# A change to a kernel

A Trainium2 kernel in raw Bass. Each change is traced through the code before it is run; then its result is given, and at the end why.

## The inputs

From the reference program:

~~~python
D_MODEL = 1024
BATCH = 1
SEQ = 256
DEPTH = 2
HEAD_DIM = 64
GROUP_W = D_MODEL // 4
MIX_W = 4 * GROUP_W
DIFF_HEADS = GROUP_W // HEAD_DIM
DIFF_QK_DIM = HEAD_DIM // 2
CONV_W = GROUP_W
CONV_KERNEL = 31
GMLP_HEADS = GROUP_W // HEAD_DIM
GMLP_W = GROUP_W
CHUNK = 128
FOX_HEADS = GROUP_W // HEAD_DIM
FOX_W = GROUP_W
D_FF = ((8 * D_MODEL // 3 + 127) // 128) * 128
Q_BLOCK = 128
N_MOD = 9
EPS = 1e-6
NEG_INF = -1e30
DIFF_Q0 = 0
DIFF_K0 = DIFF_Q0 + DIFF_HEADS * 2 * DIFF_QK_DIM
DIFF_V0 = DIFF_K0 + DIFF_HEADS * 2 * DIFF_QK_DIM
CONV0 = DIFF_V0 + DIFF_HEADS * HEAD_DIM
GMLP0 = CONV0 + 2 * CONV_W
FOX_Q0 = GMLP0 + 2 * GMLP_W
FOX_K0 = FOX_Q0 + FOX_W
FOX_V0 = FOX_K0 + FOX_W
FOX_F0 = FOX_V0 + FOX_W
IN_COLS = FOX_F0 + FOX_HEADS
DIL_GROUPS = ((128, 1), (512, 4), (2048, 16))
HEADS_PER_DIL_GROUP = 4
N_HEADS_A = HEADS_PER_DIL_GROUP * len(DIL_GROUPS)
N_HEADS_B = 6
N_HEADS_C = 6
N_HEADS = N_HEADS_A + N_HEADS_B + N_HEADS_C
MIX_WIDTH = N_HEADS * HEAD_DIM
def setup_inputs(seed=0):
    out = dict(first_inputs(seed))
    for name, value in second_inputs(seed + 1).items():
        if name != "x":
            out[name + "_2"] = value
    return out
def setup_inputs(seed=0):
    import zlib
    import numpy as np
    out = dict(_drawn_inputs(seed))
    spreads = {}
    factors = {'diff_qk_g': 7.763,
     'diff_out_g': 5.028,
     'conv_b': 7.022,
     'conv_norm_g': 5.49,
     'conv_norm_b': 8.0,
     'gmlp_norm_g': 8.0,
     'gmlp_norm_b': 8.0,
     'gmlp_bs': 3.074,
     'fox_qk_g': 8.0}
    for name, (base, spread) in spreads.items():
        noise = np.random.default_rng([zlib.crc32(name.encode()), seed]).standard_normal(out[name].shape)
        drawn = base * np.exp(spread * noise) if base else spread * noise
        out[name] = jnp.asarray(drawn.astype(out[name].dtype))
    for name, factor in factors.items():
        out[name] = (out[name] * factor).astype(out[name].dtype)
    return out
~~~

## The kernel

This version passes the check below. Parts that the changes do not touch are left out, as marked.

~~~python
from contextlib import ExitStack
import math
import numpy as np
import concourse.bass as bass
from concourse import mybir
F32 = mybir.dt.float32
F32R = mybir.dt.float32r
ALU = mybir.AluOpType
ACT = mybir.ActivationFunctionType
AX = mybir.AxisListType
P = 128
D = 1024
S = 256
L = 2
KT = D // P
# ... lines 16 to 19 left out
NEG = -1e30
# ... lines 21 to 25 left out
SCW = 384
CONV_K = 31
MIXW2 = 24 * 64
R_ADA_B, R_NORM_G, R_CONV_B, R_CONV_G, R_CONV_NB = 0, 72, 96, 98, 100
# ... lines 30 to 39 left out
def constant_tables():
    at, parts = {}, []
    def put(name, a):
        at[name] = sum(p.shape[1] for p in parts)
        parts.append(np.asarray(a, np.float32).reshape(P, -1))
# ... lines 45 to 51 left out
    rot = np.zeros((P, P))
# ... lines 53 to 61 left out
    cos, sin = np.ones((P, S)), np.zeros((P, S))
    for base in (0, 64):
        for half in (0, 8):
# ... lines 65 to 73 left out
    put("window0", by_query(lambda d: (d >= 0) & (d <= 128)))
    put("window1", by_query(lambda d: (d >= 0) & (d % 4 == 0)))
    put("window2", by_query(lambda d: (d >= 0) & (d % 16 == 0)))
    k, q = np.arange(S)[:, None], np.arange(S)[None, :]
# ... lines 78 to 84 stand in the diff
    put("cum_row", r[:, None] == 32 * np.arange(4)[None, :])
    put("one_row", r[:, None] == 32 * np.arange(4)[None, :] + 1)
    put("neg_cum_rows", -(r[:, None] % 32 == 1).astype(np.float32))
    put("one_rows", r[:, None] % 32 == 0)
    init = [0.8 - 0.6 * math.exp(-0.3 * l) for l in range(L)]
    put("lam_init", np.tile([[x, 1 - x] for x in init], (P, 1, 1)).reshape(P, 2 * L))
# ... lines 91 to 99 left out
        self.part, self.layer, self.count = "pre", None, {}
    def layers(self, block):
        for layer in range(L):
# ... lines 103 to 105 left out
        self.layer = None
# ... lines 107 to 109 left out
        self.part, self.count = part, {}
# ... lines 111 to 113 left out
    def step(self, mark=None, sem=None, by=1):
        s = sem or self.own
        self.count[s.name] = self.count.get(s.name, 0) + by
        if mark:
            self.plan.marks[self.part, mark] = (s.name, self.part, self.count[s.name])
        return by
# ... lines 120 to 125 left out
    def at(self, mark=None):
        if mark is None:
            return self._value(self.own.name, self.part, self.count.get(self.own.name, 0))
        if not self.old.marks:
            return 1
        for part in PARTS[PARTS.index(self.part)::-1]:
            if (part, mark) in self.old.marks:
                return self._value(*self.old.marks[part, mark])
        raise KeyError(mark)
    def _chunks(self, phase, n, one, two):
        layer = self.layer or 0
# ... lines 137 to 139 left out
    def freed(self, phase, i, before=False):
# ... lines 141 to 148 left out
TWO = {"z2": 32, "y": 4, "wo": 4, "up": 16, "dn": 16}
# ... lines 150 to 157 left out
FF_PARTS = ((0, 6), (6, 6), (12, 5), (17, 5))
DN_PARTS = ((0, 8), (8, 8), (16, 8), (24, 8))
assert sum(n for _, n in FF_PARTS) == FT
# ... lines 161 to 178 left out
def ada_sums(layer, c):
    return ADA_CHUNKS * layer + c - 1
Z_UNITS = (("ca", (0, 1), 768, False), ("cg", (2, 3), 1024, False), ("dq", (4,), 0, False), ("dk", (5,), 256, False),
# ... lines 182 to 189 stand in the diff
    return (SPLIT_START[phase] + i) % 2
def k_tiles(phase, i):
    if phase in ("f1out", "f2out"):
# ... lines 193 to 205 left out
        self.name, self.kind, self.maps, self.out_tile, self.half = name, kind, maps, out_tile, half
# ... lines 207 to 209 left out
HEADS_TWO = [Head(f"a{j}", "soft", [(4 * g + j, (4 * g + j) // 2, (4 * g + j) // 2, f"window{g}") for g in range(3)],
# ... lines 211 to 215 left out
ARENA = 20480 + 2 * 6 * SCW
def lag(heads, j):
    return 1 if len(heads[j].maps) == 3 else 2
STEPS_AFTER = 3
# ... lines 220 to 231 stand in the diff
    for u, h in enumerate(heads):
# ... lines 233 to 240 stand in the diff
            kind, size = ("four banks", 4) if h.kind == "diff" else ("two banks", 2)
            h.sb = [take(kind, size, f"max {h.name} {m}") for m in range(len(h.maps))]
            h.tp = [take("tp", SLOTS, f"turned {h.name} {min(m, turned - 1)}") for m in range(len(h.maps))]
            h.pb = [take("pb", 2, f"copied {h.name} {m}") for m in range(turned)]
# ... lines 245 to 252 left out
def build(nc, dram, out, at, old):
    plan = Plan()
    with ExitStack() as ctx:
        def sb(name, *shape, dtype=F32):
            return ctx.enter_context(nc.sbuf_tensor(name, [P, *shape], dtype))
        def sem(name):
            return ctx.enter_context(nc.semaphore(name))
        bank = ctx.enter_context(nc.psum_tensor("bank", [P, 8, 512], F32))
# ... lines 261 to 267 left out
        const = sb("const", n_const)
        mod = sb("mod", MOD_TILES)
        der = sb("der", 64)
        cond = sb("cond", KT)
# ... lines 272 to 277 stand in the diff
            assert start + int(np.prod(dims)) <= ARENA
            return nc.alloc_sbuf_tensor_at(name, [P, *dims], dtype=F32R, offset=arena_at + 4 * start)
        def view(start, *dims):
            n = int(np.prod(dims))
            assert start + n <= ARENA
            v = arena[:, start:start + n]
            names = " ".join(f"d{i}" for i in range(len(dims)))
            if len(dims) == 1:
                return v
            return v.rearrange(f"p ({names}) -> p {names}", **{f"d{i}": d for i, d in enumerate(dims[1:], 1)})
# ... lines 288 to 312 left out
        q2 = view(0, 24, S)
        k2 = view(6144, 12, S)
        v2 = view(9216, 2, MIXW2)
        gates = view(12288, 24, S)
        o2 = view(18432, KT, S)
# ... lines 318 to 324 stand in the diff
        ident, ones = tab("ident"), tab("ones")
        norm_total, norm_rstd = bank[:, 4, 0:S], bank[:, 4, S:2 * S]
        normed = bank[:, 5:7, 0:S]
        eps = tab("eps", 1)
        tensor_done, scalar_done = sem("tensor_done"), sem("scalar_done")
        vector_done, pool_done = sem("vector_done"), sem("pool_done")
        weights_used = sem("weights_used")
# ... lines 332 to 339 left out
        x_in, tables_in, rows_in = sem("x_in"), sem("tables_in"), sem("rows_in")
        params_in, stored = sem("params_in"), sem("stored")
# ... lines 342 to 348 stand in the diff
        n_rows_total = L * (4 + 1 + 5 + 1 + 1) + 3
        n_params = [0]
# ... lines 351 to 353 left out
        def _(sp):
# ... lines 355 to 360 left out
            def ada_fill(layer, c):
                n = ada_sums(layer, c)
                if (layer, c) == (0, ADA_FIRST):
                    sp.wait_ge(ada_reduced, 3)
                elif (layer, c) == (0, ADA_FIRST + 1):
                    sp.wait_ge(tensor_done, eng.at("first ada 1"))
                else:
                    sp.wait_ge(ada_summed, n - 1)
                sp.sem_inc(passed[2], 1)
# ... lines 370 to 433 left out
            def split(phase, i):
                r, q = slot_of(phase, i), split_slot(phase, i)
                for half, done in enumerate((weights_split, weights_free[r])):
                    k0, n = halves(phase, i)[half]
                    ks = slice(half * 4, half * 4 + n)
                    pool.wait_ge(weights_rounded, eng.split_chunk(phase, i) * 2 + half + 1)
                    pool.tensor_tensor(w_lo[:, q, ks], ring[:, r, k0:k0 + n], w_hi[:, q, ks], ALU.subtract) \
                        .then_inc(done, 1)
# ... lines 442 to 451 left out
        def _(pe):
# ... lines 453 to 456 left out
            pe.sem_inc(weights_used, eng.step(None, weights_used, 4))
            def turn(dst, src, mark=None):
                n = src.shape[0]
                i = pe.transpose(dst, src, ident[0:n, 0:n])
                if mark:
                    i.then_inc(tensor_done, eng.step(mark))
            def terms(out, w, w_lo, x, x_lo, token_major, start, stop):
                for i, (a, b) in enumerate(((w, x), (w, x_lo), (w_lo, x))):
                    if token_major:
                        a, b = b, a
                    last = mm(out, a, b, start=start and i == 0, stop=stop and i == 2)
                return last
            def half_ready(phase, i, half):
                if half == 0:
# ... lines 471 to 477 stand in the diff
                    return (slice(0, 256), slice(c * P, (c + 1) * P)) if token_major \
                        else (slice(c * P, (c + 1) * P), slice(0, S))
# ... lines 480 to 485 stand in the diff
                        for c, k in steps:
                            ws, xs = cols(c)
                            kx, kw = k_tiles(phase, i)[0] + k0 + k, half * 4 + k
                            if first and c == 0:
                                pe.wait_ge(vector_done, eng.at(f"split {first} {kx}"))
                            last = terms(outs[c], w_hi[:, q, kw, ws], w_lo[:, q, kw, ws], hn[:, kx, xs],
                                         hn_lo[:, kx, xs], token_major, kx == 0 and c == 0, kx == KT - 1 and c == 1)
                        last.then_inc(weights_used, eng.step(f"used {phase} {i}" if half else
                                                             f"half used {phase} {i}", weights_used))
            def out_product(phase, chunks, x, outs, done, free, last_x):
                total = sum(k_tiles(phase, i)[1] for i in chunks)
                for i in chunks:
# ... lines 498 to 500 left out
                    for half, (k0, n) in enumerate(halves(phase, i)):
                        half_ready(phase, i, half)
                        for c in range(2):
                            if i == chunks[0] and half == 0:
                                for by, mark in free[c:c + 1]:
                                    pe.wait_ge(by, eng.at(mark))
# ... lines 507 to 575 left out
            last.then_inc(tensor_done, eng.step("first ada 1"))
# ... lines 577 to 579 left out
            def ffn(s, layer):
                for p in range(PAIRS):
                    for r in range(2):
                        b = bank[:, 2 * (p % 2) + r].rearrange("p (c s) -> p c s", c=2)
                        free = ((silu_done, f"{s} hi {p - 2}") if r else (parts_done, f"{s} gated {p - 2}"),)
                        product(s + "in", (2 * p + r,), (b[:, 0], b[:, 1]), first=s if p == r == 0 else None,
                                free=free if p >= 2 else ())
# ... lines 587 to 589 left out
                for g in range(4):
# ... lines 591 to 593 left out
                                if g >= 2 else ((parts_done, f"{s} gated {PAIRS - 2}"),) if g == 0 else (),
                                f"{s} gated {PAIRS - 1}" if g == 0 else None)
# ... lines 596 to 610 stand in the diff
                            qq = slice(0, P) if c0 == 0 else slice(P, S)
                            last = mm(b[:, c0:c1], q[:, qi, qq], k[:, ki, 0:n], start=True, stop=not fox)
                            if fox:
                                last = mm(b[:, c0:c1], fa[:, qi, qq], fb[:, 0:n], start=False, stop=True)
                    last.then_inc(tensor_done, eng.step(f"scores {hd.name} {m}"))
            def turned(hd, q, k, tile):
                if hd.kind == "stick":
# ... lines 618 to 629 stand in the diff
                pe.wait_ge(vector_done, eng.at(f"scaled {hd.name}"))
                for m in range(len(hd.pb)):
                    pb, free = hd.pb[m]
# ... lines 633 to 639 stand in the diff
                    pe.wait_ge(vector_done, eng.at(evacuated))
                b = bank[:, 6 + hd.pair % 2].rearrange("p (a s) -> p a s", a=2)[:, hd.half]
                n = len(hd.ps)
                for m in range(n):
                    pe.wait_ge(scalar_done, eng.at(f"copied {hd.name} {m}"))
# ... lines 645 to 647 left out
                    last = mm(b[:, P:S], v[:, 1, vt * P:(vt + 1) * P], p_[:, S:SCW], start=False, stop=(m == n - 1))
                last.then_inc(tensor_done, eng.step(f"out {hd.name}"))
            def attention(heads, q_of, tile, tt, filler):
                for i in range(len(heads) + STEPS_AFTER):
# ... lines 652 to 657 stand in the diff
                    for j, hd in enumerate(heads):
                        if j + lag(heads, j) + 1 == i:
                            outputs(hd, q_of(hd)[2], tt,
                                    f"heads {heads[0].name} {hd.pair - 2}" if hd.pair >= 2 else None)
            for layer in eng.layers("one"):
# ... lines 663 to 713 left out
                def between(i):
                    if i == 0:
                        pe.wait_ge(vector_done, eng.at("mixed out"))
                    if i == 5:
                        pe.wait_ge(vector_done, eng.at("max d3 1"))
                        for j in range(2):
                            last = mm(bank[:, 0, 0:S], ones, cv[:, j, :], start=(j == 0), stop=(j == 1))
                        last.then_inc(tensor_done, eng.step("conv mean"))
                    if i == 6:
                        pe.wait_ge(scalar_done, eng.at("conv squares"))
                        for j in range(2):
                            last = mm(bank[:, 1, 0:S], ones, cg[:, j, :], start=(j == 0), stop=(j == 1))
                        last.then_inc(tensor_done, eng.step("conv var"))
                    if i == 8:
                        pe.wait_ge(vector_done, eng.at("conv centred"))
                        group_sum("od", "group64", 0)
                attention(HEADS_ONE, lambda hd: (qd, kd, vd) if hd.kind == "diff" else (qf, kf, vf),
                          tile1, turned1, between)
                pe.wait_ge(vector_done, eng.at("heads d0 3"))
                pe.wait_ge(vector_done, eng.at("od normed"))
                pe.wait_ge(scalar_done, eng.at("conv done"))
                for i in range(4):
                    plain_product("o", (i,), mix, (bank[:, 2 * (i % 2), 0:S], bank[:, 2 * (i % 2) + 1, 0:S]), f"o {i}",
                                  free=((vector_done, f"h o {2 * i - 4}"), (vector_done, f"h o {2 * i - 3}"))
                                  if i >= 2 else ())
                norm_sum("f2")
# ... lines 740 to 777 stand in the diff
                    pe.wait_ge(weights_in[s], eng.arrived("y", i))
                    if i == 0:
                        pe.wait_ge(scalar_done, eng.at("z2 out 29"))
# ... lines 781 to 786 stand in the diff
                                last = mm(b[:, c], ring[:, s, k0 + k, c * P:(c + 1) * P], o2[:, k0 + k, :],
                                          start=(k == 0), stop=(k == nk - 1))
                        if br == 1:
                            last.then_inc(tensor_done, eng.step(f"y {i}"))
                    last.then_inc(weights_free[s], 1)
# ... lines 792 to 797 left out
                for i in range(16):
                    b = bank[:, i % 4].rearrange("p (c s) -> p c s", c=2)
                    product("up", (i,), (b[:, 0], b[:, 1]), first=None if i else "up",
                            free=((parts_done, f"up split {i - 4}"),) if i >= 4 else ())
# ... lines 802 to 816 left out
        def _(act):
# ... lines 818 to 877 left out
            def round_to(phase, n):
                for i in range(ahead[0], n + 1):
                    round_chunk(phase, i)
                ahead[0] = max(ahead[0], n + 1)
# ... lines 882 to 928 left out
            def exps(hd, tile):
                st = stat[:, hd.u % 4]
                if hd.kind == "stick":
                    t = tile[:, hd.tp[0][0]]
                    act.wait_ge(tensor_done, eng.at(f"scores {hd.name} 0"))
                    if hd.tp[0][1]:
                        act.wait_ge(done_by(hd.tp[0][1]), eng.at(hd.tp[0][1]))
                    f(t, bank[:, hd.sb[0][0], 0:SCW], ACT.Abs).then_inc(scalar_done, eng.step())
                    act.wait_ge(scalar_done, eng.at())
                    f(t, t, ACT.Exp, scale=-1.0).then_inc(scalar_done, eng.step())
# ... lines 939 to 941 left out
                act.wait_ge(vector_done, eng.at(f"neg {hd.name}"))
                scale = 32 ** -0.5 if hd.kind == "diff" else 1.0
                n = len(hd.maps)
                for m in range(n):
                    b = 6 + (2 * m if hd.kind == "diff" else 0)
                    for j, (c0, c1) in enumerate(((0, P), (P, SCW))):
                        t = tile[:, hd.tp[m][0], c0:c1]
                        f(t, t, ACT.Exp, bias=st[:, b + j:b + j + 1], scale=scale,
                          accum_out=st[:, 10 + 2 * m + j:11 + 2 * m + j]) \
# ... lines 951 to 973 stand in the diff
                    after(i)
            for layer in eng.layers("one"):
# ... lines 976 to 987 left out
                act.wait_ge(weights_used, eng.at("used z 3"))
# ... lines 989 to 1031 left out
                def between(i):
# ... lines 1033 to 1035 left out
                    if i == 6:
# ... lines 1037 to 1040 left out
                        f(rstd[:], rstd[:], ACT.Exp, scale=-0.5).then_inc(scalar_done, eng.step("conv rstd"))
                    if i == 7:
                        act.wait_ge(vector_done, eng.at("heads d0 1"))
                        f(qs[:, 0], od[:].rearrange("p a s -> p (a s)"), ACT.Square) \
                            .then_inc(scalar_done, eng.step("od squares"))
                    if i == 8:
# ... lines 1047 to 1049 left out
                        for j in range(2):
                            f(mix[:, 2 + j, :], cd[:, j, :], ACT.Silu,
                              bias=par[:, R_CONV_NB + j:R_CONV_NB + j + 1],
                              scale=par[:, R_CONV_G + j:R_CONV_G + j + 1]) \
                                .then_inc(scalar_done, eng.step("conv done" if j else None))
# ... lines 1055 to 1057 left out
                norm("f2", 48)
                ffn("f2")
            for layer in eng.layers("two"):
# ... lines 1061 to 1108 stand in the diff
                ahead[0] = 0
                round_to("up", 1)
                norm("up")
                for i in range(16):
                    act.wait_ge(weights_used, eng.at(f"used up {i}"))
# ... lines 1114 to 1134 left out
        def _(dve):
# ... lines 1136 to 1213 left out
            def ffn(s, gate_at, layer):
# ... lines 1215 to 1233 left out
                for g in range(4):
# ... lines 1235 to 1237 left out
                    for c in range(2):
# ... lines 1239 to 1242 left out
                        else:
                            dve.wait_ge(weights_used, eng.at(f"used {s}out {4 * g + 3}"))
# ... lines 1245 to 1247 left out
            def maxima(hd, tile):
                st = stat[:, hd.u % 4]
                if hd.kind == "stick":
                    t, sp_ = tile[:, hd.tp[0][0]], tile[:, hd.tp[1][0]]
                    if hd.tp[1][1]:
# ... lines 1253 to 1261 stand in the diff
                    dve.sem_inc(passed[1], 1)
                    for j, (c0, c1) in enumerate(((0, P), (P, SCW))):
                        dve.tensor_tensor_reduce(
# ... lines 1265 to 1271 left out
                elif len(hd.maps) == 1:
                    i = ts(st[:, 6:8], st[:, 0:2], -1.0, None, ALU.mult)
                else:
                    i = dve.tensor_reduce(st[:, 6:8], st[:, 0:6].rearrange("p (m j) -> p j m", j=2), AX.X, ALU.max,
# ... lines 1276 to 1287 stand in the diff
                    dve.tensor_reduce(st[:, 8:10], st[:, 10:16].rearrange("p (m j) -> p j m", j=2),
                                      AX.X, ALU.add).then_inc(vector_done, eng.step())
# ... lines 1290 to 1293 left out
                if hd.kind == "diff":
                    ts(st[:, 12:14], st[:, 12:14], small[:, 4:5], None, ALU.mult).then_inc(vector_done, eng.step())
                    dve.wait_ge(vector_done, eng.at())
                    for j, (c0, c1) in enumerate(((0, P), (P, SCW))):
                        a, b = (tile[:, hd.tp[m][0], c0:c1] for m in range(2))
                        ts(a, a, st[:, 10 + j:11 + j], None, ALU.mult).then_inc(vector_done, eng.step())
# ... lines 1300 to 1308 left out
            def pair_out(heads, i, dst):
# ... lines 1310 to 1314 left out
                for a in range(2):
                    dve.tensor_copy(dst(hd)[64 * a:64 * a + 64], b[64 * a:64 * a + 64, a]) \
                        .then_inc(vector_done, eng.step(f"heads {heads[0].name} {hd.pair}" if a else None))
            tap = [0]
            def conv_taps(n):
                for j in range(tap[0], min(tap[0] + n, CONV_K)):
                    if j:
                        dve.wait_ge(vector_done, eng.at())
                    for i in range(2):
                        w = col(par, O_CW + 2 * j + i)
                        src = yp[:, i, j:j + S]
                        part = bank[:, 7, i * S:(i + 1) * S]
# ... lines 1327 to 1332 left out
            def attention(heads, tile, dst, filler):
                for i in range(len(heads) + STEPS_AFTER):
# ... lines 1335 to 1341 stand in the diff
                            pair_out(heads, j, dst)
                    filler(i)
            for layer in eng.layers("one"):
# ... lines 1345 to 1452 left out
                def between(i):
                    if i == 5:
                        dve.wait_ge(tensor_done, eng.at("conv mean"))
                        for j in range(2):
                            stt(cd[:, j, :], bank[:, 0, 0:S], -1.0 / 256, cv[:, j, :], ALU.mult, ALU.add) \
                                .then_inc(vector_done, eng.step("conv centred" if j else None))
                    if i == 7:
                        dve.wait_ge(scalar_done, eng.at("conv rstd"))
                        for j in range(2):
                            tt(cd[:, j, :], cd[:, j, :], rstd[:], ALU.mult) \
                                .then_inc(vector_done, eng.step("conv normed" if j else None))
                    if i == 9:
                        dve.wait_ge(scalar_done, eng.at("od rstd"))
                        for j in range(2):
                            stt(mix[:, j, :], od[:, j, :], col(der, 38), rr[:, 0, j * S:(j + 1) * S],
                                ALU.mult, ALU.mult).then_inc(vector_done, eng.step("od normed" if j else None))
# ... lines 1469 to 1471 left out
                for i in range(4):
                    for c in range(2):
# ... lines 1474 to 1479 left out
                        stt(h[:, k, :], bank[:, 2 * (i % 2) + c, 0:S], col(mod, 40 + k), h[:, k, :],
                            ALU.mult, ALU.add).then_inc(vector_done, eng.step(f"h o {k}"))
                        take_square(h[:, k, :], "h f2" if k == KT - 1 else None)
                dve.wait_ge(vector_done, eng.at())
# ... lines 1484 to 1489 stand in the diff
                dve.wait_ge(vector_done, eng.at())
# ... lines 1491 to 1521 stand in the diff
                for i in range(4):
                    dve.wait_ge(tensor_done, eng.at(f"y {i}"))
                    dve.wait_ge(scalar_done, eng.at(f"gate {i}"))
                    dst = merged[:, 2 * i:2 * i + 2, :]
                    t = act_tmp[:, 0].rearrange("p (c s) -> p c s", c=2)
                    for br in range(3):
# ... lines 1528 to 1531 left out
                        tt(t if br else dst, b, g, ALU.mult).then_inc(vector_done, eng.step())
                        dve.wait_ge(vector_done, eng.at())
                        if br:
                            tt(dst, dst, t, ALU.add) \
                                .then_inc(vector_done, eng.step(f"merged {i}" if br == 2 else None))
# ... lines 1537 to 1575 left out
def kernel(**inputs):
    import concourse.bacc as bacc
    from concourse.bass_utils import run_bass_kernel_spmd
    table, at = constant_tables()
    arrays = {name: np.ascontiguousarray(inputs[name]) for name in IN_NAMES}
    arrays["constants"] = table
    def program(old):
        nc = bacc.Bacc("TRN2", target_bir_lowering=False, num_devices=1)
        dram = {n: nc.dram_tensor(f"in_{n}", a.shape, mybir.dt.from_np(a.dtype), kind="ExternalInput").ap()
# ... lines 1585 to 1587 left out
    _, counted = program(Plan())
    nc, _ = program(counted)
    r = run_bass_kernel_spmd(nc, [{f"in_{n}": a for n, a in arrays.items()}], core_ids=[0])
    return r.results[0]["out_0"]
~~~

## The check

Each version is built for the chip and then run in the instruction-level simulator with its race detector on. The run must end, and the outputs must be finite and agree with the reference within bounds. A version can fail by a data race, a semaphore race, a deadlock, NaN or inf, wrong values, a read of memory that it has not written, or a refusal by the build. The simulator fills memory that was never written with NaN and refuses most reads of bytes that still belong to an earlier tile. The race detector takes semaphore waits and drains, with what follows from them, as order. Queue order serves between TensorE's matmuls and transposes, except in the row-tile case below; on another engine it does not order a compute instruction's write after an earlier compute instruction's read, whatever the distance. It also counts as data races, when nothing orders them, two engines on one PSUM bank and 32-partition quadrant, reads included; two matmuls from different row tiles of one tiling mode into one bank and quadrant; and two Pool instructions in which different Q7 cores both read or both write the same 16 partitions, the cores being counted from each operand's start partition. A wait on an engine's compute instruction covers its earlier compute instructions. Most reads of SBUF or PSUM bytes last written under another tensor's name are refused, padding included.

## Change 1, to the kernel above

~~~diff
--- before.py
+++ after.py
@@ -78,7 +78,7 @@
     before = (k < q).astype(np.float32)
     before = np.concatenate([before[:P, :], before[P:, P:]], axis=1)
     put("before", before)
-    put("before_neg", np.where(before > 0, 0.0, NEG))
+    put("before_neg", np.where(before > 0, 0.0, -2.0 ** 100))
     put("in32", r[:, None] // 32 == np.arange(4)[None, :])
     put("in64", r[:, None] // 64 == np.arange(2)[None, :])
     put("in64_eighth", (r[:, None] // 64 == np.arange(2)[None, :]) * 0.125)
@@ -182,8 +182,12 @@
            ("dv", (6,), 512, True), ("fq", (7,), 1792, False), ("fk", (8,), 2048, False), ("fv", (9,), 2304, True),
            ("gu", (10,), 1280, False), ("gv", (11,), 1536, True))
 FOX_F0 = 2560
-Z2_UNITS = tuple((f"{'qkvgg'[i // 6]}{i if i >= 18 else i % 6}", (2 * i, 2 * i + 1) if i < 2 else (i + 2,),
-                  256 * i, 12 <= i < 18) for i in range(30))
+Z2_ORDER = (0, 6, 1, 7, 2, 8, 3, 9, 4, 10, 12, 13, 14, 15, 16, 5, 11, 17, *range(18, 30))
+ROTARY = Z2_ORDER[:10]
+BEFORE_HEADS = 13
+Z2_UNITS = tuple((i, (2 * p, 2 * p + 1) if p < 2 else (p + 2,), 256 * i, 12 <= i < 18) for p, i in enumerate(Z2_ORDER))
+Z2_BETWEEN = [((BEFORE_HEADS + i, 0), (BEFORE_HEADS + i, 1)) for i in range(15)]
+Z2_BETWEEN += [((p, half),) for p in (28, 29) for half in range(2)]
 def slot_of(phase, i):
     return (START[phase] + i) % RING
 def split_slot(phase, i):
@@ -220,12 +224,13 @@
 SLOTS = 6
 def place_heads(heads):
     n = {"two banks": 0, "four banks": 0, "tp": 0, "pb": 0, "ps": 0}
+    banks = {"two banks": (2, 3), "four banks": (2, 3, 0, 1), "pb": (4, 5)}
     last = {}
     def take(kind, size, frees):
         i = n[kind] % size
         n[kind] += 1
-        if kind in ("two banks", "four banks"):
-            kind, i = "sb", (2, 3, 0, 1)[i]
+        if kind in banks:
+            kind, i = "bank", banks[kind][i]
         before = last.get((kind, i))
         last[kind, i] = frees
         return i, before
@@ -233,8 +238,8 @@
         h.u, h.pair = u, u // 2
         if h.kind == "stick":
             h.sb = [take("two banks", 2, f"sp {h.name}")]
-            h.tp = [take("tp", SLOTS, f"copied {h.name} 0"), take("tp", SLOTS, f"arg {h.name}")]
-            h.pb = [take("pb", 2, f"argm {h.name}")]
+            h.tp = [take("tp", SLOTS, f"sp {h.name}"), take("tp", SLOTS, f"arg {h.name}")]
+            h.pb = [take("pb", 2, f"copied {h.name} 0")]
             h.ps = [take("ps", SLOTS, f"out {h.name}")]
         else:
             turned = 1 if h.kind == "diff" else len(h.maps)
@@ -272,6 +277,7 @@
         norm2 = sb("norm2", 40)
         stat = sb("stat", 4, 16)
         small = sb("small", 64)
+        ident_r, unseen = sb("ident_r", P, dtype=F32R), sb("unseen", P, dtype=F32R)
         arena = sb("arena", ARENA)
         arena_at = nc.sbuf_base - 4 * ARENA
         def rounded(name, start, *dims):
@@ -318,7 +324,7 @@
         merged = view(9216, KT, S)
         up2 = rounded("up2", 0, 32, 2, S)
         tile2, turned2 = view(20480, SLOTS, SCW), view(20480 + SLOTS * SCW, SLOTS, SCW)
-        raw, rot_tmp = view(20480, 2, 2 * S), view(20480 + 4 * S, 2, 2 * S)
+        raw, by_cos = view(20480, 2, 2 * S), view(20480 + 4 * S, 2, S)
         result, result_rows = view(0, KT, S), view(KT * S, 2, D)
         def tab(name, n=P, off=0):
             return const[:, at[name] + off:at[name] + off + n]
@@ -342,7 +348,7 @@
         passed = [sem("tensor_passed"), sem("vector_passed"), sem("sync_passed")]
         def done_by(mark):
             return {"turned": tensor_done, "arg": tensor_done, "out": tensor_done, "copied": scalar_done,
-                    "max": vector_done, "sp": vector_done, "argm": vector_done}[mark.split()[0]]
+                    "max": vector_done, "sp": vector_done, "neg": vector_done}[mark.split()[0]]
         block = ctx.enter_context(nc.Block())
         assert L == 2
         n_rows = [0]
@@ -471,7 +477,7 @@
                     pe.wait_ge(weights_split, eng.split_chunk(phase, i) + 1)
                 else:
                     pe.wait_ge(weights_free[slot_of(phase, i)], eng.freed(phase, i))
-            def product(phase, chunks, outs, token_major=False, free=(), first=None):
+            def product(phase, chunks, outs, token_major=False, free=(), first=None, part=(0, 1)):
                 for by, mark in free:
                     pe.wait_ge(by, eng.at(mark))
                 def cols(c):
@@ -480,6 +486,8 @@
                 for i in chunks:
                     q = split_slot(phase, i)
                     for half, (k0, n) in enumerate(halves(phase, i)):
+                        if half not in part:
+                            continue
                         half_ready(phase, i, half)
                         steps = [(c, k) for k in range(n) for c in range(2)] if first \
                             else [(c, k) for c in range(2) for k in range(n)]
@@ -596,15 +604,22 @@
                     of = ada_chunk(s + "out", g, layer)
                     if of:
                         ada_reduce(*of)
-            def scores(hd, q, k):
+            def stick_scores(b, q, k, qi, ki, stop):
+                mm(b[:, 0:256], k[:, ki, 0:P], q[:, qi, :], start=True, stop=False)
+                mm(b[:, 256:384], k[:, ki, P:S], q[:, qi, P:S], start=False, stop=False)
+                for c0 in (0, 256):
+                    last = mm(b[:, c0:c0 + P], ident_r[:], unseen[:], start=False, stop=stop and c0 > 0)
+                return last
+            def scores(hd, q, k, maps=(0, 1)):
                 for m, (qi, ki, _, _) in enumerate(hd.maps):
+                    if m not in maps:
+                        continue
                     sbk, free = hd.sb[m]
                     if free:
-                        pe.wait_ge(vector_done, eng.at(free))
+                        pe.wait_ge(done_by(free), eng.at(free))
                     b = bank[:, sbk]
                     if hd.kind == "stick":
-                        mm(b[:, 0:256], k[:, ki, 0:P], q[:, qi, :], start=True, stop=True)
-                        last = mm(b[:, 256:384], k[:, ki, P:S], q[:, qi, P:S], start=True, stop=True)
+                        last = stick_scores(b, q, k, qi, ki, True)
                     else:
                         fox = hd.kind == "fox"
                         for c0, c1, n in ((0, P, P), (P, SCW, S)):
@@ -618,12 +633,11 @@
                     (qi, ki, _, _), (pb, free) = hd.maps[0], hd.pb[0]
                     if free:
                         pe.wait_ge(done_by(free), eng.at(free))
-                    b, sp_ = bank[:, 4 + pb], tile[:, hd.tp[1][0], :]
-                    mm(b[:, 0:256], k[:, ki, 0:P], q[:, qi, :], start=True, stop=False)
+                    b, sp_ = bank[:, pb], tile[:, hd.tp[1][0], :]
+                    stick_scores(b, q, k, qi, ki, False)
                     pe.wait_ge(vector_done, eng.at(f"sp {hd.name}"))
                     mm(b[:, 0:256], tab("neg_suffix"), sp_[:, 0:256], start=False, stop=False)
-                    mm(b[:, 128:256], tab("neg_ones"), sp_[:, 256:384], start=False, stop=True)
-                    mm(b[:, 256:384], k[:, ki, P:S], q[:, qi, P:S], start=True, stop=False)
+                    mm(b[:, 128:256], tab("neg_ones"), sp_[:, 256:384], start=False, stop=False)
                     mm(b[:, 256:384], tab("neg_suffix"), sp_[:, 256:384], start=False, stop=True) \
                         .then_inc(tensor_done, eng.step(f"arg {hd.name}"))
                     return
@@ -633,7 +647,7 @@
                     if free:
                         pe.wait_ge(scalar_done, eng.at(free))
                     for j in range(3):
-                        turn(bank[:, 4 + pb, j * P:(j + 1) * P], tile[:, hd.tp[m][0], j * P:(j + 1) * P],
+                        turn(bank[:, pb, j * P:(j + 1) * P], tile[:, hd.tp[m][0], j * P:(j + 1) * P],
                              f"turned {hd.name} {m}" if j == 2 else None)
             def outputs(hd, v, tt, evacuated):
                 if evacuated and hd.half == 0:
@@ -652,6 +666,8 @@
                     if i < len(heads):
                         scores(heads[i], *q_of(heads[i])[:2])
                     filler(i)
+                    if i < len(heads) and len(heads[i].maps) == 3:
+                        scores(heads[i], *q_of(heads[i])[:2], maps=(2,))
                     for j, hd in enumerate(heads):
                         if j + lag(heads, j) == i:
                             turned(hd, *q_of(hd)[:2], tile)
@@ -740,38 +756,36 @@
                 ffn("f2", layer)
             for layer in eng.layers("two"):
                 norm_sum("z2")
-                def z2_unit(i):
-                    name, chunks, _, tm = Z2_UNITS[i]
-                    b = bank[:, i % 4] if i < 18 else bank[:, i % 2]
-                    b = b.rearrange("p (c s) -> p c s", c=2)
-                    free = ()
-                    if 4 <= i:
-                        free = ((scalar_done, f"z2 out {i - 4 if i < 18 else i - 2}"),)
-                    product("z2", chunks, (b[:, 0], b[:, 1]), token_major=tm, free=free,
-                            first="z2" if i == 0 else None)
-                def rotate(i):
-                    pe.wait_ge(scalar_done, eng.at(f"z2 out {i}"))
-                    if i >= 2 and i not in (6, 7):
-                        pe.wait_ge(vector_done, eng.at(f"rotated {i - 2}"))
-                    if i in (6, 7):
-                        pe.wait_ge(vector_done, eng.at(f"rotated {i - 3}"))
-                    mm(bank[:, 5 + i % 2], tab("rotate"), raw[:, i % 2, :], start=True, stop=True) \
-                        .then_inc(tensor_done, eng.step(f"rotary {i}"))
-                for i in range(18):
-                    z2_unit(i)
-                    if 1 <= i <= 12 and (i - 1) not in (5, 11):
-                        rotate(i - 1)
-                pe.wait_ge(vector_done, eng.at("rotated 10"))
-                pe.wait_ge(scalar_done, eng.at("z2 out 17"))
-                for g in range(2):
-                    z2_unit(18 + g)
-                done = [20]
+                def freed_by(p):
+                    i = Z2_UNITS[p][0]
+                    return (vector_done, f"by cos {i}") if i in ROTARY else (scalar_done, f"z2 out {i}")
+                def z2_unit(p, part=(0, 1)):
+                    _, chunks, _, tm = Z2_UNITS[p]
+                    b = (bank[:, p % 4] if p < BEFORE_HEADS else bank[:, p % 2]).rearrange("p (c s) -> p c s", c=2)
+                    before = p - (4 if p <= BEFORE_HEADS else 2)
+                    product("z2", chunks, (b[:, 0], b[:, 1]), token_major=tm, part=part,
+                            free=(freed_by(before),) if before >= 0 and 0 in part else (),
+                            first="z2" if p == 0 else None)
+                def rotate(n):
+                    pe.wait_ge(scalar_done, eng.at(f"z2 out {ROTARY[n]}"))
+                    if n >= 2:
+                        pe.wait_ge(vector_done, eng.at(f"rotated {ROTARY[n - 2]}"))
+                    mm(bank[:, 5 + n % 2], tab("rotate"), raw[:, n % 2, :], start=True, stop=True) \
+                        .then_inc(tensor_done, eng.step(f"rotary {ROTARY[n]}"))
+                for p in range(BEFORE_HEADS):
+                    z2_unit(p)
+                    if 1 <= p <= len(ROTARY):
+                        rotate(p - 1)
+                pe.wait_ge(vector_done, eng.at(f"rotated {ROTARY[-1]}"))
+                pe.wait_ge(scalar_done, eng.at("z2 out 14"))
+                pe.wait_ge(vector_done, eng.at("unseen in parts"))
                 def filler(i):
-                    if done[0] < 30:
-                        z2_unit(done[0])
-                        done[0] += 1
+                    for p, half in Z2_BETWEEN[i]:
+                        z2_unit(p, (half,))
+                    for unit, step in ((15, 5), (16, 9), (5, 11), (11, 11), (17, 13)):
+                        if step == i:
+                            pe.wait_ge(scalar_done, eng.at(f"z2 out {unit}"))
                 attention(HEADS_TWO, lambda hd: (q2, k2, v2), tile2, turned2, filler)
-                pe.wait_ge(vector_done, eng.at("heads a0 7"))
                 y_parts = (("a", 0, 2), ("b", 2, 3), ("c", 5, 3))
                 for i in range(4):
                     s = slot_of("y", i)
@@ -781,6 +795,8 @@
                     if i >= 2:
                         pe.wait_ge(vector_done, eng.at(f"merged {i - 2}"))
                     for br, (_, k0, nk) in enumerate(y_parts):
+                        if i == 0:
+                            pe.wait_ge(vector_done, eng.at(f"heads a0 {(1, 4, 7)[br]}"))
                         b = bank[:, 3 * (i % 2) + br].rearrange("p (c s) -> p c s", c=2)
                         for c in range(2):
                             for k in range(nk):
@@ -951,23 +967,23 @@
                             .then_inc(scalar_done, eng.step(f"exp {hd.name}" if m == n - 1 and j else None))
             def copies(hd, tile, tt):
                 if hd.kind == "stick":
-                    act.wait_ge(vector_done, eng.at(f"argm {hd.name}"))
+                    act.wait_ge(tensor_done, eng.at(f"arg {hd.name}"))
                     if hd.ps[0][1]:
                         act.wait_ge(tensor_done, eng.at(hd.ps[0][1]))
-                    f(tt[:, hd.ps[0][0]], tile[:, hd.tp[0][0]], ACT.Exp) \
+                    f(tt[:, hd.ps[0][0]], bank[:, hd.pb[0][0], 0:SCW], ACT.Exp) \
                         .then_inc(scalar_done, eng.step(f"copied {hd.name} 0"))
                     return
                 for m in range(len(hd.pb)):
                     act.wait_ge(tensor_done, eng.at(f"turned {hd.name} {m}"))
                     if hd.ps[m][1]:
                         act.wait_ge(tensor_done, eng.at(hd.ps[m][1]))
-                    f(tt[:, hd.ps[m][0]], bank[:, 4 + hd.pb[m][0], 0:SCW], ACT.Copy) \
+                    f(tt[:, hd.ps[m][0]], bank[:, hd.pb[m][0], 0:SCW], ACT.Copy) \
                         .then_inc(scalar_done, eng.step(f"copied {hd.name} {m}"))
-            def attention(heads, tile, tt, before, after):
+            def attention(heads, tile, tt, between, after):
                 for i in range(len(heads) + STEPS_AFTER):
-                    before(i)
                     if i < len(heads):
                         exps(heads[i], tile)
+                    between(i)
                     for j, hd in enumerate(heads):
                         if j + lag(heads, j) == i:
                             copies(hd, tile, tt)
@@ -1061,48 +1077,45 @@
                 ahead[0] = 0
                 round_to("z2", 1)
                 norm("z2")
-                for i in range(18):
-                    chunks = Z2_UNITS[i][1]
-                    round_to("z2", chunks[-1] + 1)
+                def copy_out(p):
+                    i, chunks, _, _ = Z2_UNITS[p]
                     act.wait_ge(weights_used, eng.at(f"used z2 {chunks[-1]}"))
-                    b = bank[:, i % 4]
-                    if i in (5, 11):
-                        if i == 5:
-                            for a in range(2):
-                                f(q2[:, 4 * i:4 * i + 4, :].rearrange("p (t a) s -> p t a s", a=2)[:, :, a],
-                                  b.rearrange("p (t s) -> p t s", t=2), ACT.Identity,
-                                  scale=tab("in64_eighth", 1, a)) \
-                                    .then_inc(scalar_done, eng.step(f"z2 out {i}" if a else None))
-                        else:
-                            f(k2[:, 10:12, :], b.rearrange("p (t s) -> p t s", t=2), ACT.Copy) \
-                                .then_inc(scalar_done, eng.step(f"z2 out {i}"))
-                    elif i < 12:
-                        j = i % 2
-                        if i >= 2:
-                            act.wait_ge(vector_done, eng.at(f"rotated {i - 2 if i not in (7,) else i - 3}"))
-                            if i == 6:
-                                act.wait_ge(vector_done, eng.at("rotated 4"))
-                        f(raw[:, j], b, ACT.Copy).then_inc(scalar_done, eng.step(f"z2 out {i}"))
+                    b = bank[:, p % 4] if p < BEFORE_HEADS else bank[:, p % 2]
+                    if i in ROTARY:
+                        if p >= 2:
+                            act.wait_ge(tensor_done, eng.at(f"rotary {ROTARY[p - 2]}"))
+                        f(raw[:, p % 2], b, ACT.Copy).then_inc(scalar_done, eng.step(f"z2 out {i}"))
+                        return
+                    b = b.rearrange("p (t s) -> p t s", t=2)
+                    if i == 5:
+                        for a in range(2):
+                            f(q2[:, 4 * i:4 * i + 4, :].rearrange("p (t a) s -> p t a s", a=2)[:, :, a], b, ACT.Identity,
+                              scale=tab("in64_eighth", 1, a)).then_inc(scalar_done, eng.step(f"z2 out {i}" if a else None))
+                        return
+                    if i == 11:
+                        dst = k2[:, 10:12, :]
+                    elif i < 18:
+                        dst = v2[:, :, 256 * (i - 12):256 * (i - 11)]
                     else:
-                        c = 256 * (i - 12)
-                        f(v2[:, :, c:c + 256], b.rearrange("p (t s) -> p t s", t=2), ACT.Copy) \
-                            .then_inc(scalar_done, eng.step(f"z2 out {i}"))
-                def gate_copy(i):
-                    round_to("z2", min(Z2_UNITS[i][1][-1] + 1, TWO["z2"] - 1))
-                    act.wait_ge(weights_used, eng.at(f"used z2 {Z2_UNITS[i][1][-1]}"))
-                    c = 2 * (i - 18)
-                    f(gates[:, c:c + 2, :], bank[:, i % 2].rearrange("p (t s) -> p t s", t=2), ACT.Copy) \
-                        .then_inc(scalar_done, eng.step(f"z2 out {i}"))
-                for g in range(2):
-                    gate_copy(18 + g)
-                done = [20]
-                def filler(i):
-                    if i and done[0] < 30:
-                        gate_copy(done[0])
-                        done[0] += 1
-                attention(HEADS_TWO, tile2, turned2, filler, lambda i: None)
+                        dst = gates[:, 2 * (i - 18):2 * (i - 17), :]
+                    f(dst, b, ACT.Copy).then_inc(scalar_done, eng.step(f"z2 out {i}"))
+                for p in range(BEFORE_HEADS):
+                    round_to("z2", Z2_UNITS[p][1][-1] + 1)
+                    copy_out(p)
+                def between(i):
+                    if i + 1 < len(Z2_BETWEEN):
+                        p, half = Z2_BETWEEN[i + 1][0]
+                        if half == 0:
+                            round_to("z2", p + 2)
+                def after(i):
+                    p, half = Z2_BETWEEN[i][-1]
+                    if half == 1:
+                        copy_out(p)
+                attention(HEADS_TWO, tile2, turned2, between, after)
                 functions("sigmoid_and_others")
                 for i in range(4):
+                    if i == 2:
+                        act.wait_ge(scalar_done, eng.at("z2 out 29"))
                     for br in range(3):
                         g = gates[:, 8 * br + 2 * i:8 * br + 2 * i + 2, :]
                         f(g, g, ACT.Sigmoid).then_inc(scalar_done, eng.step(f"gate {i}" if br == 2 else None))
@@ -1253,9 +1266,7 @@
                         dve.wait_ge(tensor_done, eng.at(hd.tp[1][1]))
                     dve.wait_ge(scalar_done, eng.at(f"ln {hd.name}"))
                     stt(sp_, bank[:, hd.sb[0][0], 0:SCW], 0.0, t, ALU.max, ALU.add) \
-                        .then_inc(vector_done, eng.step())
-                    dve.wait_ge(vector_done, eng.at())
-                    tt(sp_, sp_, tab("before", SCW), ALU.mult).then_inc(vector_done, eng.step(f"sp {hd.name}"))
+                        .then_inc(vector_done, eng.step(f"sp {hd.name}"))
                     return
                 for m, (_, _, _, mask) in enumerate(hd.maps):
                     dve.wait_ge(tensor_done, eng.at(f"scores {hd.name} {m}"))
@@ -1276,12 +1287,9 @@
                                           negate=True)
                 i.then_inc(vector_done, eng.step(f"neg {hd.name}"))
             def scaling(hd, tile):
+                if hd.kind == "stick":
+                    return
                 st = stat[:, hd.u % 4]
-                if hd.kind == "stick":
-                    dve.wait_ge(tensor_done, eng.at(f"arg {hd.name}"))
-                    tt(tile[:, hd.tp[0][0]], bank[:, 4 + hd.pb[0][0], 0:SCW], tab("before_neg", SCW), ALU.add) \
-                        .then_inc(vector_done, eng.step(f"argm {hd.name}"))
-                    return
                 dve.wait_ge(scalar_done, eng.at(f"exp {hd.name}"))
                 n = len(hd.maps)
                 if n == 3:
@@ -1335,7 +1343,7 @@
                     if i < len(heads):
                         maxima(heads[i], tile)
                     for j, hd in enumerate(heads):
-                        if j + (lag(heads, j) if hd.kind == "stick" else 1) == i:
+                        if j + 1 == i:
                             scaling(hd, tile)
                     for j in range(len(heads)):
                         if j + lag(heads, j) + 1 == i:
@@ -1484,6 +1492,9 @@
                 scale_norm("f2", lambda k: col(der, 16 + k), 48)
                 ffn("f2", 64, layer)
             for layer in eng.layers("two"):
+                if layer == 0:
+                    for dst, src in ((ident_r, "ident"), (unseen, "before_neg")):
+                        dve.tensor_copy(dst[:], tab(src)).then_inc(vector_done, eng.step("unseen in parts"))
                 before = (f"two{layer - 1}", "dn") if layer else (f"one{L - 1}", "f2")
                 eng.alias("seven z2", before[0], f"{before[1]} added 7")
                 eng.alias("h z2", before[0], f"{before[1]} squares 7")
@@ -1491,31 +1502,31 @@
                 scale_norm("z2", lambda k: col(norm2, 8 * layer + k))
                 cosb = tab("cos", S).rearrange("p (o s) -> p o s", o=1).to_broadcast([P, 2, S])
                 sinb = tab("sin", S).rearrange("p (o s) -> p o s", o=1).to_broadcast([P, 2, S])
-                for i in [x for x in range(12) if x not in (5, 11)]:
+                for n, i in enumerate(ROTARY):
                     dve.wait_ge(tensor_done, eng.at(f"rotary {i}"))
-                    a = rot_tmp[:, 0].rearrange("p (c s) -> p c s", c=2)
-                    b = rot_tmp[:, 1].rearrange("p (c s) -> p c s", c=2)
-                    src = raw[:, i % 2].rearrange("p (c s) -> p c s", c=2)
-                    rot = bank[:, 5 + i % 2].rearrange("p (c s) -> p c s", c=2)
+                    src = bank[:, n % 4].rearrange("p (c s) -> p c s", c=2)
+                    rot = bank[:, 5 + n % 2].rearrange("p (c s) -> p c s", c=2)
                     half = i % 6 == 4
-                    n = 1 if half else 2
-                    tt(a[:, 0:n], rot[:, 0:n], sinb[:, 0:n], ALU.mult).then_inc(vector_done, eng.step())
-                    tt(b[:, 0:n], src[:, 0:n], cosb[:, 0:n], ALU.mult).then_inc(vector_done, eng.step())
+                    t = 1 if half else 2
+                    tt(by_cos[:, 0:t], src[:, 0:t], cosb[:, 0:t], ALU.mult) \
+                        .then_inc(vector_done, eng.step(None if half else f"by cos {i}"))
+                    tt(rot[:, 0:t], rot[:, 0:t], sinb[:, 0:t], ALU.mult).then_inc(vector_done, eng.step())
                     dve.wait_ge(vector_done, eng.at())
                     if i < 6:
-                        tt(a[:, 0:n], a[:, 0:n], b[:, 0:n], ALU.add).then_inc(vector_done, eng.step())
-                        if half:
-                            dve.tensor_copy(a[:, 1], src[:, 1]).then_inc(vector_done, eng.step())
+                        dst = q2[:, 4 * i:4 * i + 4, :].rearrange("p (t a) s -> p t a s", a=2)
+                        tt(rot[:, 0:t], rot[:, 0:t], by_cos[:, 0:t], ALU.add).then_inc(vector_done, eng.step())
+                        for m in range(2 if half else 0):
+                            ts(dst[:, 1, m], src[:, 1], tab("in64_eighth", 1, m), None, ALU.mult) \
+                                .then_inc(vector_done, eng.step(f"by cos {i}" if m else None))
                         dve.wait_ge(vector_done, eng.at())
-                        dst = q2[:, 4 * i:4 * i + 4, :].rearrange("p (t a) s -> p t a s", a=2)
                         for m in range(2):
-                            ts(dst[:, :, m], a, tab("in64_eighth", 1, m), None, ALU.mult) \
+                            ts(dst[:, 0:t, m], rot[:, 0:t], tab("in64_eighth", 1, m), None, ALU.mult) \
                                 .then_inc(vector_done, eng.step(f"rotated {i}" if m else None))
                     else:
                         k0 = 2 * (i - 6)
                         if half:
-                            dve.tensor_copy(k2[:, k0 + 1, :], src[:, 1]).then_inc(vector_done, eng.step())
-                        tt(k2[:, k0:k0 + n, :], a[:, 0:n], b[:, 0:n], ALU.add) \
+                            dve.tensor_copy(k2[:, k0 + 1, :], src[:, 1]).then_inc(vector_done, eng.step(f"by cos {i}"))
+                        tt(k2[:, k0:k0 + t, :], rot[:, 0:t], by_cos[:, 0:t], ALU.add) \
                             .then_inc(vector_done, eng.step(f"rotated {i}"))
                     dve.wait_ge(vector_done, eng.at())
                 attention(HEADS_TWO, tile2, lambda hd: o2[:, hd.out_tile, :], lambda i: None)
~~~

### Trace

1. Hunks in order.
- `before_neg` fill becomes -2^100.
- `Z2_UNITS` is reordered by `Z2_ORDER`, with 13 units before the heads and `Z2_BETWEEN` for 19 steps.
- `place_heads` returns real bank numbers, and the stick frees change to `sp` and `copied`.
- `ident_r` and `unseen` are new F32R tiles, 512 bytes per partition each. `rot_tmp` gives way to `by_cos`.
- `done_by` drops `argm` and gains `neg`.
- `product` gets `part`.
- `stick_scores` adds the mask by matmul, and `scores` gets `maps`.
- `turned`, `copies`, `maxima` and `scaling` lose the DVE mask passes.
- The z2 and rotary loops are rewritten on PE, ACT and DVE. The y waits are split per branch, and a gate wait is added.

2. Mask values. `before` has columns 0:128 (keys and queries below 128), 128:256 (all ones) and 256:384 (the same triangle). `unseen` copies the first 128 columns of `before_neg`, and `stick_scores` adds it at c0 = 0 and 256, which are exactly the two triangles. A power of two survives rounding to F32R. A masked score becomes -2^100: Abs gives 2^100, Exp(-) gives 0, ln(1+0) gives 0, and `max(x,0)+t` gives 0. Hence `sp` needs no product with `before`, and the final Exp gives 0. No inf arises.

3. PSUM bits. `stick_scores` starts with `start=True` on 0:256, then uses `start=False` on 256:384. The Trainium skill's PSUM page says that the first clears the whole 2 KiB bank's bits, so the second overwrites and the mask matmuls then add. In `turned` the suffix terms follow with `start=False` everywhere, and the last one carries `arg`. Under the old form a second `start=True` came in mid-bank; it is gone. Values agree.

4. New tiles. DVE writes `ident_r` and `unseen` in layer 0 of "two" under mark `unseen in parts`; the second copy overwrites the mark. PE executes `pe.wait_ge(vector_done, eng.at("unseen in parts"))` before `attention`. In layer 1 `at` walks back through PARTS and finds the layer 0 mark. Both are allocated before `arena`, so `arena_at = nc.sbuf_base - 4 * ARENA` still names the arena. The SBUF total cannot be formed from the printed lines; growth is 1 KiB, less `before` nothing.

5. Stick slots. Does `dve.wait_ge(tensor_done, eng.at(hd.tp[1][1]))` ever meet a `sp` mark, which belongs to vector_done? The a heads take 3 tp each (12), the b heads one each if single-map (18), and the c heads two each from 18. So tp[0] gets slots 0, 2, 4, 0, 2, 4 and tp[1] gets 1, 3, 5, 1, 3, 5. The fourth stick head follows `sp c0` in slot 0 and `arg c0` in slot 1. Parity keeps tp[1] on `turned` or `arg`, both tensor_done. ACT's tp[0] wait uses `done_by`, which maps `sp` to vector_done. The exact head list is left out; any even count before the sticks gives this.

6. Stick banks. `pb` returns 4 or 5, and the three uses drop `4 +`. The next writer of a pb bank waits on `copied`, through `done_by` or scalar_done, after ACT's read of that bank. Scores banks are freed by `sp`, issued after `ln`, so ACT's Abs read is also over. DVE no longer touches 4 and 5 during heads.

7. Rotary, first trips. PE runs unit 0, unit 1, rotate 0, unit 2, rotate 1. Rotate n waits `z2 out`, so ACT has left bank n%4 before DVE, woken by `rotary`, reads it. Unit 4 writes bank 0 after `by cos 0`. ACT overwrites `raw[:, p % 2]` after `rotary ROTARY[p-2]`, and PE is now the only reader of raw. Rotate n overwrites bank 5+n%2 after `rotated ROTARY[n-2]`. No wait points forward, so no cycle.

8. DVE inside the loop. `by_cos` and the in-place `rot` product precede a wait; the add into `rot` precedes another; the final `ts` reads it. Each `tt` has at most one PSUM input. In the half cases (4 and 10), `by cos` sits on the last read of `src[:, 1]`, so the bank is freed only then. The loop-end wait orders the next `by_cos` write.

9. Bank hand-over. p=13 uses bank 1 and waits on p=9 (`by cos 10`, bank 1). p=14 uses bank 0 and waits on p=12; p=15 waits on p=13. Banks 2 and 3 were last held by p=10 and 11; `z2 out 14` (p=12) covers both. Bank 5 (and 6) is covered by `rotated 10`. `by_cos` and `raw` share bytes with `tile2`, but DVE writes the first tile after its own waits on rotary 10.

10. When are late units needed? Step i of `Z2_BETWEEN` gives units 15, 16, 5, 11, 17, then 18 on. By pairs, c heads stand at u=10 to 15. q2 tiles 18 and 19 come from unit 4's unrotated half, so the scores at steps 10 and 11 need nothing new. Step 12 needs q2[20:24] and k2[10:12], awaited in filler 11. V unit 15 serves outputs from step 7 (awaited at 5), 16 from step 11 (at 9), 17 from step 15 (at 13). Each wait is early enough.

11. Split halves. Step 15 does (28,0), step 16 (28,1), step 17 (29,0), step 18 (29,1). Half 1 begins at kx=4, so start is false and it accumulates in bank 0 or 1, which the two-bank heads never use. ACT's `between(i)` rounds chunk p+2 for step i+1: step 0 gives 16, step 16 gives 31; chunk 15 comes from the pre-loop (14+1). Rounding chunk i+16 needs chunk i+14 used, which is PE's step i-1.

12. Three-map heads. `scores` for map 2 comes after filler(i). Filler(i) needs rounding from `between(i-1)`, after exps(i-1), after map 2 of step i-1. That is earlier in PE order, so no loop closes.

13. Gates. Sigmoid i reads units 18+4br+i, written by ACT itself. Units up to 27 are copied in after(14); head 15's `act.wait_ge(scalar_done, eng.at())` after Abs covers them. Units 28 and 29 belong to i = 2 and 3, behind the new `z2 out 29` wait.

14. y branches. i=0 uses banks 0, 1, 2: banks 0 and 1 are behind `z2 out 29`, bank 2 behind `heads a0 7`. Branches wait for pairs 1, 4, 7, which match tiles 0:2, 2:5, 5:8. Banks 4 and 5 come at i=1, after `copied` was awaited in outputs.

15. Weighing. No place gave a fault. The sync loader of z2, `mm` and the head list are left out, which is the remaining doubt. The riskiest new access is DVE reading the product bank directly in the rotary, closed by `free=(freed_by(before),)` with the `by cos` marks. The forecast is that the version passes.

Verdict before the run: it passes the check (chance of passing: 80 in 100).

### Result

The version passed the check. It also gave the right result on a Trainium2 chip.

## Why change 1 passed

A near version failed with a data race:

~~~text
RaceCondition: Single-core race (core 0)
READ(arena) without proper synchronization with prior op WRITE(arena) which is Activation instruction #864, but this READ is only synchronized with Activation instructions through #863.
Prior Instruction I-20189 : ACT Activation wait:S[weights_used]>=418 out=[dt.float32@arena_set+17408:[[25088, 128], [1, 512]]] in=[dt.float32@bank_set:[[4096, 128], [1, 512]], 0, 1, 0] func=ActivationFunctionType.Copy  update:S[scalar_done]++1
[cut]
~~~

From that version to this one:

~~~diff
--- before.py
+++ after.py
@@ -1115,5 +1115,5 @@
                 functions("sigmoid_and_others")
                 for i in range(4):
-                    if i == 3:
+                    if i == 2:
                         act.wait_ge(scalar_done, eng.at("z2 out 29"))
                     for br in range(3):
~~~

The fragile place is the in-place `ACT.Sigmoid` over `gates`, which reads what ACT itself copied there. Sigmoid `i`, branch `br`, reads unit 18 + 4·br + i. The change spreads units 28 and 29 over the last four steps of `Z2_BETWEEN`, so they are copied in `after(16)` and `after(18)`.

Units up to 27 are copied by `after(14)`; the `act.wait_ge(scalar_done, eng.at())` after Abs, in the last head's `exps` at step 15, covers them. No printed ACT wait on its own work follows until `if i == 2:` with `act.wait_ge(scalar_done, eng.at("z2 out 29"))`. A wait on an engine's compute instruction covers its earlier compute instructions, so this one covers unit 28 too.

The near version put that wait at `i == 3`. Its message names a Copy writing at arena+17408, which is 12288 + 20·256: `gates` tile 20, unit 28. The unordered READ is cut from the message; likely it is the Sigmoid at i = 2, br = 2. The message leaves the reader's engine out; with the repair, which only moves an ACT wait to before the reads at i = 2, it shows that ACT's queue order alone does not order the read after that write.

In the kernel before the change, units 20 to 29 were copied at steps 1 to 10, so later heads' waits covered them.

The trace in hindsight. The forecast was right. Step 13 decided it: units 28 and 29 at i = 2 and 3, behind the `z2 out 29` wait. Step 15 ranked the rotary's direct bank read as riskiest and did not name this wait.

One false step, 11: "Rounding chunk i+16 needs chunk i+14 used, which is PE's step i-1". At step 16 that gives chunk 32, but the chunk is 31; two before it is chunk 29, p = 27, used at step 14. The conclusion stands, though the rounding wait itself is left out.

Steps 5 and 10 rested on the left-out `HEADS_TWO`, and step 2's logarithm on left-out lines. The pass settles the doubts on the loader, `mm` and the head list for this run.

To carry over. When copies are moved towards the end of a loop, find for each later same-engine read the wait or drain that now covers the copy it reads, and check it stands before the first iteration that reads that copy, not only before the last iteration.
